# A change to a kernel

A Trainium2 kernel in raw Bass. Each change is traced through the code before it is run; then its result is given, and at the end why.

## The inputs

From the reference program:

~~~python
D_MODEL = 1024
BATCH = 1
SEQ = 256
DEPTH = 4
N_MIXERS = 3
N_LAYERS_A = (DEPTH + 2) // 3
N_LAYERS_B = (DEPTH + 1) // 3
N_LAYERS_C = DEPTH // 3
DEEPNORM_ALPHA = (2.0 * DEPTH) ** 0.25
DEEPNORM_BETA = (8.0 * DEPTH) ** -0.25
LN_EPS = 1e-5
F32 = jnp.float32
GDN_HEADS = 8
GDN_HEAD_DIM = 128
GDN_WIDTH = GDN_HEADS * GDN_HEAD_DIM
GDN_CONV = 5
GDN_CHUNK = 64
GDN_IN = 4 * GDN_WIDTH + 4 * GDN_HEADS
ATT_HEADS = 16
ATT_KV_HEADS = 4
ATT_HEAD_DIM = 64
ATT_GROUP = ATT_HEADS // ATT_KV_HEADS
ATT_WINDOW = 128
ATT_QBLOCK = 128
ATT_KSPAN = ATT_QBLOCK + 2 * ATT_WINDOW
ATT_IN = (ATT_HEADS + 2 * ATT_KV_HEADS) * ATT_HEAD_DIM
REL_BUCKETS = 32
REL_MAX_DIST = 128
POOL_WINDOWS = (2, 4, 8, 16)
POOL_GROUPS = len(POOL_WINDOWS)
POOL_GROUP_DIM = D_MODEL // POOL_GROUPS
N_EXPERTS = 16
N_EXPERT_GROUPS = 4
EXPERTS_PER_GROUP = N_EXPERTS // N_EXPERT_GROUPS
TOP_K = 2
EXPERT_DIM = 512
MOE_BLOCK = 256
kernel_name = "hybrid_gdn_swa_pool_moe_encoder"
~~~

The reference program's inputs, by name, type and shape:

~~~text
x: float32 [1, 256, 1024]
a_w_in: float32 [2, 1024, 4128]
a_conv: float32 [2, 5, 3072]
a_A_log: float32 [2, 2, 8]
a_dt_bias: float32 [2, 2, 8]
a_norm_w: float32 [2, 128]
a_w_out: float32 [2, 1024, 1024]
b_w_in: float32 [1, 1024, 1536]
b_sink: float32 [1, 16]
b_w_out: float32 [1, 1024, 1024]
rel_bias: float32 [32, 16]
c_w_in: float32 [1, 1024, 1024]
c_w_group: float32 [1, 4, 256, 256]
c_scale: float32 [1, 1024]
c_w_out: float32 [1, 1024, 1024]
router_w: float32 [1024, 16]
router_b: float32 [16]
moe_w_gate: float32 [4, 16, 1024, 512]
moe_w_up: float32 [4, 16, 1024, 512]
moe_w_down: float32 [4, 16, 512, 1024]
ln_g: float32 [4, 2, 1024]
ln_b: float32 [4, 2, 1024]
~~~

## The kernel

This version passes the check below. Parts that the changes do not touch are left out, as marked.

~~~python
import concourse.bass as bass
from concourse import mybir
from contextlib import ExitStack
F32 = mybir.dt.float32
I32 = mybir.dt.int32
U8 = mybir.dt.uint8
ALU = mybir.AluOpType
ACT = mybir.ActivationFunctionType
AX = mybir.AxisListType
P = 128
D = 1024
SEQ = 256
NT = SEQ // P
NC = D // P
HALF = 512
DEPTH = 4
# ... lines 17 to 29 left out
LEVELS = 7
# ... lines 31 to 42 left out
    def at(self, n):
        return self.base + n
    def close(self, n):
        self.base += n
def bc(ap, axis, n):
    dims = [list(x) for x in ap.ap]
    dims.insert(axis, [0, n])
    return bass.AP(ap.tensor, ap.offset, dims)
# ... lines 51 to 54 left out
        self.nc, self.ctx, self.ins = nc, ctx, ins
# ... lines 56 to 60 left out
        self.WD = [sb(f"WD{b}", [P, NF, D]) for b in range(2)]
# ... lines 62 to 66 left out
        self.C = sb("C", [P, CONST_COLS])
        self.MASK = sb("MASK", [P, LEVELS * 6 * P], U8)
        self.small = sb("small", [P, 440])
        self.maxcnt = sb("maxcnt", [P, 1], I32)
        self.bank = [ctx.enter_context(nc.psum_tensor(f"bank{i}", [P, HALF], F32)) for i in range(8)]
        c = self.C
        self.ident = c[:, 0:128]
        self.alphaI = c[:, 128:256]
        self.tri = c[:, 256:512]
        self.big = c[:, 512:896]
# ... lines 77 to 83 left out
    def sem(self, name):
        if name not in self.sems:
            self.sems[name] = Sem(self.nc, self.ctx, name)
        return self.sems[name]
CONST_COLS = 1344
def load_inputs(k, first_loads):
    nc, ins = k.nc, k.ins
    with nc.Block() as block:
        loaded, turned = k.sem("in_loaded"), k.sem("in_turned")
        router = k.sem("router_loaded")
        @block.sync
        def _(sp):
            sp.dma_start(k.X[:], ins["x"][0].rearrange("(t p) d -> p t d", p=P)).then_inc(loaded.h, 16)
            sp.dma_start(k.C[:], ins["const_f"]).then_inc(loaded.h, 16)
            first_loads(sp)
            sp.dma_start(k.RW[:], ins["router_w"].rearrange("(k p) e -> p k e", p=P)).then_inc(router.h, 16)
            sp.dma_start(k.RB[:], bass.AP(ins["router_b"].tensor, 0, [[0, P], [1, NE]])).then_inc(router.h, 16)
            for j, name in enumerate(("ln_g", "ln_b")):
                sp.dma_start(k.norms_raw[64 * j:64 * j + 64, :], ins[name].rearrange("l w (c p) -> (l w c) p", p=P)) \
                    .then_inc(k.sem("norms_loaded").h, 16)
        @block.tensor
        def _(pe):
            pe.wait_ge(loaded.h, 32)
            transpose_x(k, k.X, [turned] * NT)
        @block.scalar
        def _(act):
            for c in range(NC // 2):
                act.wait_ge(turned.h, NT)
                nc.scalar.copy(k.XT[:, 2 * c:2 * c + 2, :], k.bank[4 + c][:, :])
        loaded.close(32)
        turned.close(NT)
# ... lines 115 to 126 left out
def load_down(k, eng, layer, e, to, loaded):
    w = k.ins["moe_w_down"].rearrange("l e a b -> (l e) a b")[bass.ds(layer * NE + e, 1)]
    eng.dma_start(to[:, :, :], w.rearrange("o (k p) n -> p (o k) n", p=P)).then_inc(loaded.h, 16)
# ... lines 130 to 132 left out
def prefetch_first_pair(k, eng, layer):
    for b in range(2):
        load_gate_up(k, eng, layer, b, k.WGU[b], k.sem(f"gu_loaded{b}"))
        load_down(k, eng, layer, b, k.WD[b], k.sem(f"wd_loaded{b}"))
def prefetch_third(k, eng, layer):
    gu, wd = third_buffers(k)
    load_gate_up(k, eng, layer, 2, gu, k.sem("third_gu_loaded"))
    for b in range(2):
        load_down(k, eng, layer, 2 + b, wd[b], k.sem("third_wd_loaded0" if b == 0 else "third_wd_loaded1"))
def load_norm(k, eng, layer, which):
# ... lines 143 to 148 stand in the diff
    stats = k.small[:, 0:24]
    mv = k.small[:, 24:28]
    rstd = k.small[:, 28:30]
    shifted = k.small[:, 30:31]
    XN = k.SC[:, 0:2048].rearrange("p (t n) -> p t n", t=NT)
    column = lambda shift, c: k.LNT[:, 64 * shift + (2 * layer + which) * NC + c:64 * shift + (2 * layer + which) * NC + c + 1]
    with nc.Block() as block:
        ln_loaded, var_ready, sqrt_done, scale_ready, xn_ready, x_ready, turned, xt_ready, stored, chain = (
# ... lines 157 to 169 left out
        def _(dve):
            n = [0]
            def link(ins):
                n[0] += 1
                ins.then_inc(chain.h, 1)
                dve.wait_ge(chain.h, chain.at(n[0]))
            for t in range(NT):
                for h in range(2):
                    nc.vector.bn_stats(stats[:, 12 * t + 6 * h:12 * t + 6 * h + 6], k.bank[2 * t + h][:, :]).then_inc(chain.h, 1)
                    n[0] += 1
            dve.wait_ge(chain.h, chain.at(n[0]))
# ... lines 181 to 185 left out
            nc.vector.scalar_tensor_tensor(shifted, mv[:, 0:1], -1.0, rstd[:, 0:1], ALU.mult, ALU.mult).then_inc(scale_ready.h, 1)
            for h in range(2):
                last_one = nc.vector.tensor_scalar(XN[:, 1, h * HALF:(h + 1) * HALF], k.bank[2 + h][:, :], mv[:, 2:3],
                                                   rstd[:, 1:2], ALU.subtract, ALU.mult)
            last_one.then_inc(xn[1].h, 1)
            dve.wait_ge(ln_loaded.h, ln_loaded.at(32))
            for t in range(NT):
                dve.wait_ge(xn[t].h, xn[t].at(1))
                link(nc.vector.tensor_tensor(k.X[:, t, :], XN[:, t, :], gain, ALU.mult))
                nc.vector.tensor_tensor(k.X[:, t, :], k.X[:, t, :], shift, ALU.add).then_inc(x_ready.h, 1)
# ... lines 196 to 201 stand in the diff
            for h in range(2):
                ins = nc.scalar.activation(XN[:, 0, h * HALF:(h + 1) * HALF], k.bank[h][:, :], ACT.Identity, bias=shifted, scale=rstd[:, 0:1])
            ins.then_inc(xn[0].h, 1)
            if not last:
                act.wait_ge(turned.h, turned.at(NT))
# ... lines 207 to 217 stand in the diff
                    pe.wait_ge(xt_ready.h, xt_ready.at(c + 1))
                    for t in range(NT):
                        nc.tensor.matmul(k.bank[t][:, 0:NE], k.XT[:, c, t * P:(t + 1) * P], k.RW[:, c, :],
# ... lines 221 to 266 left out
def route(k, layer):
    nc = k.nc
    T = moe_tables(k)
# ... lines 270 to 275 left out
    with nc.Block() as block:
        scored, masked, placed, chain = (k.sem(n) for n in (
            "scored", "masked", "placed", "route_chain"))
        @block.tensor
        def _(pe):
# ... lines 281 to 284 left out
            nc.tensor.matmul(k.bank[6][:, 0:NE], k.strict, m[:, 0, :], start=True, stop=True)
            nc.tensor.matmul(k.bank[6][:, NE:2 * NE], k.ones, m[:, 0, :], start=True, stop=False)
# ... lines 287 to 292 stand in the diff
                last = nc.scalar.activation(score[:, t * NE:(t + 1) * NE], k.bank[t][:, 0:NE], ACT.Sigmoid)
            last.then_inc(scored.h, 1)
        @block.vector
        def _(dve):
            n = [0]
            def link(ins):
                n[0] += 1
                ins.then_inc(chain.h, 1)
                dve.wait_ge(chain.h, chain.at(n[0]))
            def rank(values, groups, out):
# ... lines 303 to 306 left out
                nc.vector.tensor_tensor(g3, bc(v, 2, 4), bc(v, 3, 4), ALU.is_gt).then_inc(chain.h, 1)
# ... lines 308 to 322 left out
            nc.vector.tensor_tensor(mask.rearrange("p (g i) -> p g i", i=4), top.rearrange("p (g i) -> p g i", i=4),
                                    bc(gtop, 2, 4), ALU.mult).then_inc(masked.h, 1)
# ... lines 325 to 328 left out
            link(nc.vector.tensor_tensor(T["gate"], gated.rearrange("p (t e) -> p t e", t=NT), bc(den, 2, NE), ALU.mult))
# ... lines 330 to 339 left out
class ExpertLoop:
    def __init__(self, k, pre, third=False):
        self.k, self.T = k, moe_tables(k)
# ... lines 343 to 348 left out
        self.silu_done = s("silu_done")
# ... lines 350 to 357 left out
        self.wd_loaded = [k.sem("wd_loaded0"), k.sem("wd_loaded1")]
# ... lines 359 to 378 left out
        k, T = self.k, self.T
# ... lines 380 to 402 left out
        k, T = self.k, self.T
# ... lines 404 to 433 left out
    def copy_xg(self, act, n, half):
        act.wait_ge(self.gathered.h, self.gathered.at(2 * n + half + 1))
        self.k.nc.scalar.copy(self.T["XG"][:, 4 * half:4 * half + 4, :].rearrange("p c s -> p (c s)"),
                              self.k.bank[4][:, :]).then_inc(self.xg_ready.h, 1)
    def silu(self, act, n, b):
        act.wait_ge(self.up_done[b].h, self.up_done[b].at(n + 1))
        self.k.nc.scalar.activation(self.T["H"], self.k.bank[6][:, 0:256], ACT.Silu).then_inc(self.silu_done.h, 1)
# ... lines 441 to 445 left out
    def select(self, dve, n, pair):
        k, T = self.k, self.T
        k.nc.vector.tensor_copy(T["own"], T["both"][:, :, bass.ds(2 * pair, 2)]).then_inc(self.one_hot.h, 1)
# ... lines 449 to 455 left out
    def hidden(self, dve, n, b):
        dve.wait_ge(self.silu_done.h, self.silu_done.at(2 * n + b + 1))
        self.k.nc.vector.tensor_tensor(self.T["H"], self.T["H"], self.k.bank[6][:, 256:512], ALU.mult).then_inc(self.h_ready.h, 1)
# ... lines 459 to 480 left out
def experts(k, layer, next_loads=None):
# ... lines 482 to 550 left out
def experts_overflow(k, layer):
# ... lines 552 to 556 left out
    def over_passes(eng, step, before=None):
# ... lines 558 to 615 left out
def project_and_close(k, WO, w_sem, w_count, layer, loads=None):
# ... lines 617 to 625 left out
def pool_first_loads(k, j):
# ... lines 627 to 632 left out
def pool_mixer(k, j, layer):
# ... lines 634 to 639 left out
    W = SEQ + 2 * EDGE
    buf = [k.SC[:, 1024 + 544 * i:1568 + 544 * i].rearrange("p (c w) -> p c w", c=2) for i in range(3)]
    scale = k.small[:, 330:338]
    mix = k.WD[1].rearrange("p f n -> p (f n)")[:, 0:2048].rearrange("p (c t) -> p c t", c=NC)
    w_in, w_out = k.sem("mix_in_loaded"), k.sem("mix_out_loaded")
    with nc.Block() as block:
        side, u_done, padded, chain, mixed, grouped = (k.sem(n) for n in (
# ... lines 647 to 655 left out
            load_down(k, sp, layer, 0, k.WD[0], k.sem("wd_loaded0"))
# ... lines 657 to 681 left out
        def _(dve):
            n = [0]
            def link(ins):
                n[0] += 1
                ins.then_inc(chain.h, 1)
                dve.wait_ge(chain.h, chain.at(n[0]))
# ... lines 688 to 691 left out
            for g, win in enumerate(POOL):
# ... lines 693 to 696 left out
                a, back, fore, lo, hi = u, 1, 0, 1, W
                to, half = 1, 1
                while True:
# ... lines 700 to 706 left out
                    lo, hi = lo + back, hi - fore
# ... lines 708 to 719 left out
def attention_first_loads(k, j):
# ... lines 721 to 724 left out
def attention(k, j, layer):
# ... lines 726 to 816 left out
    with nc.Block() as block:
        head_ready, scores_done, maxed, probs_raw, probs_ready, turned, pt_ready, o_done, o_ready, chain = (
# ... lines 819 to 888 left out
        def _(dve):
            with dve.Fori(0, KVH // 2) as i:
# ... lines 891 to 899 left out
                def link(ins):
                    signal(ins)
                    dve.wait_ge(chain.h, chain.at(PER * i + count[0]))
                def maxima(u):
# ... lines 904 to 910 left out
                    nc.vector.tensor_tensor(es, nmx, sink, ALU.subtract).then_inc(maxed.h, 1)
# ... lines 912 to 919 left out
                def keep(u):
                    g, pr, t = place(u)
                    dve.wait_ge(o_done.h, o_done.at(UNITS * i + u + 1))
# ... lines 923 to 944 left out
SYS = 8
FIRST = [(r, x, 4 * r + 2 * x + r) for r in range(2) for x in range(2)]
SECOND = [(r, x, 4 * r + 2 * x + 1 - r) for r in range(2) for x in range(2)]
def gdn_first_loads(k, j):
    def go(sp):
        T = gdn_tiles(k)
        side = k.sem("gdn_side_loaded")
        sp.dma_start(T["GW"], k.ins["a_w_in"][j][:, 4 * D:4 * D + 32].rearrange("(c p) n -> p c n", p=P)).then_inc(side.h, 16)
        for name, tile, n in (("a_A_log", T["alog"], 16), ("a_dt_bias", T["dt"], 16)):
            sp.dma_start(tile, bass.AP(k.ins[name].tensor, j * n, [[0, P], [1, n]])).then_inc(side.h, 16)
        sp.dma_start(T["taps_raw"], bass.AP(k.ins["a_conv"].tensor, j * TAPS * 3 * D, [[P, TAPS * 3 * GH], [1, P]])).then_inc(side.h, 16)
        for x in range(2):
            load_head(k, sp, j, x, x)
    return go
# ... lines 959 to 998 left out
    T = gdn_tiles(k)
    w = k.ins["a_w_in"][j]
    for part in range(3):
        eng.dma_start(T["WH"][x][:, :, part, :], w[:, bass.ds(part * D + h * P, P)].rearrange("(c p) n -> p c n", p=P)) \
           .then_inc(k.sem(f"gdn_head_loaded{x}").h, 16)
def gdn_gates(k, j):
    nc = k.nc
    T = gdn_tiles(k)
# ... lines 1007 to 1011 left out
    with nc.Block() as block:
        side, gates_done, shifted, soft, betas, g_ready, sums_done, taps_turned, chain, achain = (
# ... lines 1014 to 1016 left out
        def _(sp):
            sp.dma_start(T["NW"], bass.AP(k.ins["a_norm_w"].tensor, j * P, [[0, P], [1, P]])).then_inc(w_in.h, 16)
            if j == 0:
                sp.dma_start(k.staged, k.ins["const_mask"]).then_inc(k.sem("mask_loaded").h, 16)
            sp.dma_start(T["WZ"], k.ins["a_w_in"][j][:, 3 * D:4 * D].rearrange("(c p) n -> p c n", p=P)).then_inc(w_in.h, 16)
        @block.tensor
        def _(pe):
# ... lines 1024 to 1029 left out
            nc.tensor.transpose(k.bank[5][:, 0:120], T["taps_raw"], k.ident[0:120, 0:120]).then_inc(taps_turned.h, 1)
            for piece in project_head(k, pe, 0, 0, (4, 3)):
                piece()
            if j == 0:
                pe.wait_ge(k.sem("norms_loaded").h, 32)
                nc.tensor.transpose(k.bank[2][:, 0:P], k.norms_raw, k.ident).then_inc(k.sem("norms_turned").h, 1)
# ... lines 1036 to 1044 left out
        def _(act):
            n = [0]
            def link(ins):
                n[0] += 1
                ins.then_inc(achain.h, 1)
                act.wait_ge(achain.h, achain.at(n[0]))
# ... lines 1051 to 1053 left out
            nc.scalar.activation(tmp2, tmp2, ACT.Ln, bias=1.0).then_inc(soft.h, 1)
            nc.scalar.activation(T["alog"], T["alog"], ACT.Exp).then_inc(soft.h, 1)
            nc.scalar.activation(inner(q(2)), by_chunk(k.bank[7][:, 0:64])[:, :, 16:32], ACT.Exp, scale=-1.0).then_inc(soft.h, 1)
            act.wait_ge(betas.h, betas.at(2))
            nc.scalar.activation(q(3), q(1), ACT.Exp).then_inc(soft.h, 1)
            nc.scalar.activation(q(5), q(5), ACT.Exp).then_inc(soft.h, 1)
            achain.close(n[0])
        @block.vector
        def _(dve):
            n = [0]
            def link(ins):
                n[0] += 1
                ins.then_inc(chain.h, 1)
                dve.wait_ge(chain.h, chain.at(n[0]))
            dve.wait_ge(gates_done.h, gates_done.at(1))
            link(nc.vector.tensor_tensor(by_chunk(tmp), by_chunk(k.bank[7][:, 0:64])[:, :, 0:16], bc(T["dt"], 1, NT), ALU.add))
            nc.vector.scalar_tensor_tensor(tmp2, tmp, -1.0, tmp, ALU.mult, ALU.max).then_inc(shifted.h, 1)
            dve.wait_ge(soft.h, soft.at(3))
            link(nc.vector.scalar_tensor_tensor(tmp, tmp, 0.0, tmp2, ALU.max, ALU.add))
            nc.vector.scalar_tensor_tensor(inner(q(0)), by_chunk(tmp), -1.0, bc(T["alog"], 1, NT), ALU.mult, ALU.mult).then_inc(g_ready.h, 1)
# ... lines 1074 to 1081 left out
            nc.vector.tensor_tensor(inner(q(5)), by_chunk(k.bank[6][:, 32:64]), inner(q(1)), ALU.subtract).then_inc(betas.h, 1)
# ... lines 1083 to 1093 left out
def project_head(k, pe, p, x, banks=(7, 6)):
    T = gdn_tiles(k)
    head, pads = k.sem(f"gdn_head_loaded{x}"), k.sem("gdn_pad_ready")
    def piece(i):
        def go():
            part, half = i // 2, i % 2
# ... lines 1100 to 1110 left out
def gdn_heads(k, j, layer):
    nc = k.nc
    T = gdn_tiles(k)
    PADt, CV, QK, N, VB, own = T["PAD"], T["CV"], T["T"], T["N"], T["VB"], T["own"]
    mm = lambda ap, n: ap[:, n * P:(n + 1) * P]
# ... lines 1116 to 1124 left out
    def picked_one(ap, n, level, odd):
# ... lines 1126 to 1128 left out
        return bass.AP(a.tensor, a.offset + start, [list(a.ap[0]), [2 * s, P // (2 * s)], [1, s]])
    def compact(ap, level):
        return ap.rearrange("p (b s) -> p b s", s=1 << level)
    def mask(level, r, odd):
        lo = (3 * level + r + odd) * 256
        return compact(k.MASK[:, lo:lo + 256], level)
# ... lines 1135 to 1141 stand in the diff
    LV = LEVELS - 1
    with nc.Block() as block:
        def wait(eng, name, p, per=1, nth=None):
            eng.wait_ge(s[name].h, s[name].at(per * p + (per if nth is None else nth)))
        def over_pairs(eng, prologue, body):
# ... lines 1147 to 1152 left out
        def _(sp):
# ... lines 1154 to 1164 left out
            wait(sp, "z_done", PAIRS - 1)
            load_gate_up(k, sp, layer, 1, k.WGU[1], k.sem("gu_loaded1"))
        @block.gpsimd
        def _(pool):
            def eyes(p):
                if not isinstance(p, int) or p > 0:
                    wait(pool, "vb_done", p - 1)
                nc.gpsimd.tensor_copy(T["X"].rearrange("p (m n) -> p m n", m=SYS), bc(k.ident, 1, SYS))
                nc.gpsimd.tensor_copy(T["XT"].rearrange("p (m n) -> p m n", m=SYS), bc(k.ident, 1, SYS)).then_inc(s["eye_ready"].h, 1)
            for p in range(PAIRS):
# ... lines 1175 to 1180 stand in the diff
                        t = i // 4
                        if i == 0:
                            if nxt is not None:
                                pe.wait_ge(s["pad_ready"].h, s["pad_ready"].at(2 * (2 * nxt + 2)))
                            else:
                                wait(pe, "z_ready", p - 1)
# ... lines 1187 to 1189 left out
                        if i == 7:
                            last.then_inc(s["z_done"].h, 1)
                    return go
                return [piece(i) for i in range(8)]
            def body(p, nxt, nxt2):
                late = project_head(k, pe, nxt, 1) if nxt is not None else []
                early = project_head(k, pe, nxt2, 0) if nxt2 is not None else []
                gate = project_z(p, nxt)
                def fill(pieces, count=1):
# ... lines 1199 to 1220 stand in the diff
                        for c in range(NT):
                            if x == 1 and part == 0 and c == 0:
                                wait(pe, "dd_ready", p, 3, 1)
# ... lines 1224 to 1229 stand in the diff
                        nc.tensor.matmul(mm(k.bank[x], c), qk(x, 1, c), qk(x, 1, c), start=True, stop=True)
# ... lines 1231 to 1236 stand in the diff
                last.then_inc(s["nmT_done"].h, 1)
                fill(late, 1)
                fill(gate, 1 if nxt is None else 0)
                wait(pe, "mt_ready", p)
                group = lambda r: range(4 * r, 4 * r + 4)
                for l in range(1, LEVELS):
                    for r in range(2):
                        wait(pe, "x_ready", p, 2 * LV, 2 * l - 1 + r)
# ... lines 1245 to 1248 left out
                    for r in range(2):
                        wait(pe, "t1_ready", p, 2 * LV, 2 * l - 1 + r)
                        wait(pe, "xt_ready", p, 2 * LEVELS, 2 * l - 1 + r)
                        if l < LV:
                            for n in group(r):
                                last = nc.tensor.matmul(k.bank[3 * r + 1][:, n % 4 * 64:n % 4 * 64 + 64], mm(T["XT"], n), picked_one(T["D"], n, l, 0), start=True, stop=True)
                            last.then_inc(s["p1_done"].h, 1)
                        for n in group(r):
                            last = nc.tensor.matmul(k.bank[3 * r + 2][:, n % 4 * 64:n % 4 * 64 + 64], mm(T["D"], n), picked_one(T["XT"], n, l, 1), start=True, stop=True)
                        last.then_inc(s["p2_done"].h, 1)
# ... lines 1259 to 1262 left out
                if nxt2 is not None:
                    wait(pe, "z_ready", p)
# ... lines 1265 to 1280 left out
                last.then_inc(s["vb_done"].h, 1)
                fill(early, 1)
                wait(pe, "vn_ready", p)
                for x in range(2):
                    for c in range(NT):
                        for r in range(2):
# ... lines 1287 to 1298 stand in the diff
            def pads(p, x):
                f = 2 * p + x
                act.wait_ge(s[f"proj_done{x}"].h, s[f"proj_done{x}"].at(p + 1))
                if not (isinstance(p, int) and p == 0):
                    act.wait_ge(s["conv_done"].h, s["conv_done"].at(f - 1))
                qk_bank, v_bank = (4, 3) if isinstance(p, int) and f == 0 else (7, 6)
                nc.scalar.copy(PADt[x][:, 0:2, 2:258], k.bank[qk_bank][:, :].rearrange("p (j n) -> p j n", j=2)).then_inc(s["pad_ready"].h, 1)
                nc.scalar.copy(PADt[x][:, 2, 2:258], k.bank[v_bank][:, 0:SEQ]).then_inc(s["pad_ready"].h, 1)
            def silus(p):
# ... lines 1308 to 1331 stand in the diff
                nc.scalar.copy(QK[:, 0:512], k.bank[2][:, :])
                nc.scalar.copy(QK[:, 512:1024], k.bank[3][:, :]).then_inc(s["nt_ready"].h, 1)
                wait(act, "dd_ready", p, 3, 3)
                nc.scalar.activation(T["AQ"], T["AQ"], ACT.Exp).then_inc(s["decay_ready"].h, 1)
# ... lines 1336 to 1340 left out
                for l in range(1, LEVELS):
                    for r in range(2):
                        wait(act, "t1_done", p, 2 * LV, 2 * l - 1 + r)
                        nc.scalar.copy(picked(T["D"], r, l, 0), compact(k.bank[3 * r][:, 0:256], l)).then_inc(s["t1_ready"].h, 1)
                wait(act, "z_done", p)
                if not (isinstance(p, int) and p == 0):
                    wait(act, "pair_done", p - 1)
                nc.scalar.activation(T["ZT"], k.bank[6][:, :], ACT.Silu).then_inc(s["z_ready"].h, 1)
                wait(act, "s_done", p)
# ... lines 1350 to 1369 stand in the diff
            def convolve(p, x):
                f = 2 * p + x
                base = CF * f
                def begin():
                    if not (isinstance(f, int) and f == 0):
# ... lines 1375 to 1392 left out
                def end():
                    dve.wait_ge(s["front_chain"].h, s["front_chain"].at(base + CF))
                    nc.vector.memset(k.small[:, 400 + x:401 + x], 0.0).then_inc(s["conv_done"].h, 1)
                return [begin] + [tap(t) for t in range(TAPS)] + [end]
# ... lines 1397 to 1402 stand in the diff
                steps = []
                if nxt is not None:
                    steps = convolve(nxt, 0) + convolve(nxt, 1)
# ... lines 1406 to 1409 left out
                def link(ins):
                    n[0] += 1
                    ins.then_inc(s["chain"].h, 1)
                    dve.wait_ge(s["chain"].h, s["chain"].at(CB * p + n[0]))
                carried = [0]
# ... lines 1415 to 1445 stand in the diff
                    x, c = m // 2 % 2, m % 2
                    last = nc.vector.scalar_tensor_tensor(mm(T["NM"], m), mm(T["NM"], m), scalar(6, m), mm(k.bank[x], c), ALU.mult, ALU.mult)
                last.then_inc(s["nm_ready"].h, 1)
                wait(dve, "decay_ready", p, 2, 2)
                for x in range(2):
                    a = T["AQ"].rearrange("p (r x n) -> p r x n", r=2, x=2)[:, :, x, :]
# ... lines 1452 to 1456 left out
                for r in range(2):
                    nc.vector.copy_predicated(picked(T["X"], r, 0, 0), mask(0, r, 0), picked(T["NM"], r, 0, 0)).then_inc(s["x_ready"].h, 1)
# ... lines 1459 to 1462 left out
                for l in range(1, LEVELS):
                    ahead(1 if l == 1 else 3)
                    for r in range(2):
                        if l < LV:
                            wait(dve, "p1_done", p, 2 * LV - 2, 2 * l - 1 + r)
                            carry()
                            nc.vector.copy_predicated(picked(T["X"], r, l, 0), mask(l, r, 0), compact(k.bank[3 * r + 1][:, 0:256], l)).then_inc(s["x_ready"].h, 1)
                        wait(dve, "p2_done", p, 2 * LV, 2 * l - 1 + r)
# ... lines 1471 to 1481 left out
                    nc.vector.tensor_copy(pair_of(T["NM"], r, True), src)
# ... lines 1483 to 1488 left out
                wait(dve, "vb_done", p)
                for r in range(2):
                    last = nc.vector.tensor_copy(pair_of(T["NM"], r, False), k.bank[1][:, 256 * r:256 * r + 256].rearrange("p (x n) -> p x n", x=2))
                last.then_inc(s["vn_ready"].h, 1)
                for i, (r, x, m) in enumerate(SECOND):
                    last = nc.vector.tensor_scalar(mm(T["O"], 2 * x + m % 2), mm(k.bank[0], i), scalar(3, m), None, ALU.mult)
                last.then_inc(s["os_ready"].h, 1)
                wait(dve, "os_ready", p)
# ... lines 1497 to 1508 stand in the diff
                        z = T["Z"][:, c, bass.ds((2 * p + x) * P, P)]
                        last = nc.vector.scalar_tensor_tensor(z, mm(T["O"], i), T["oss"][:, i:i + 1], mm(T["ZT"], 2 * c + x), ALU.mult, ALU.mult)
                last.then_inc(s["pair_done"].h, 1)
                n[0] += 1
                nc.vector.memset(k.small[:, 439:440], 0.0).then_inc(s["chain"].h, 1)
                assert n[0] == CB
            def prologue():
# ... lines 1516 to 1519 left out
                nc.vector.memset(T["D"], 0.0)
# ... lines 1521 to 1523 left out
                dve.wait_ge(w_in.h, w_in.at(32))
                if j == 0:
# ... lines 1526 to 1531 stand in the diff
        w_in.close(32)
        s["front_chain"].close(CF * GH)
# ... lines 1534 to 1540 stand in the diff
def deltanet(k, j, layer):
    nc = k.nc
    T = gdn_tiles(k)
    gdn_gates(k, j)
    gdn_heads(k, j, layer)
    w_out = k.sem("mix_out_loaded")
    turned, copied = k.sem("gdn_out_turned"), k.sem("gdn_out_copied")
    with nc.Block() as block:
        @block.sync
        def _(sp):
            load_norm(k, sp, layer, 0)
            load_down(k, sp, layer, 1, k.WD[1], k.sem("wd_loaded1"))
        @block.tensor
        def _(pe):
            residual(k)
            for t in range(NT):
                for c in range(NC):
                    last = nc.tensor.transpose(k.bank[4 + c // 2][:, (c % 2) * SEQ + t * P:(c % 2) * SEQ + t * P + P],
                                               T["Z"][:, t, c * P:(c + 1) * P], k.ident)
            last.then_inc(turned.h, 1)
            pe.wait_ge(copied.h, copied.at(4))
            pe.wait_ge(w_out.h, w_out.at(32))
            for t in range(NT):
                for h in range(2):
                    for c in range(NC):
                        rows = k.M[:, 1024 * c:1024 * c + 1024] if c < 6 else T["WO2"][:, 1024 * (c - 6):1024 * (c - 5)]
                        nc.tensor.matmul(k.bank[2 * t + h][:, :], k.XT[:, c, t * P:(t + 1) * P], rows[:, h * HALF:(h + 1) * HALF],
                                         start=False, stop=(c == NC - 1), skip_group_check=True)
        @block.scalar
        def _(act):
            act.wait_ge(turned.h, turned.at(1))
            for c in range(NC // 2):
                nc.scalar.copy(k.XT[:, 2 * c:2 * c + 2, :], k.bank[4 + c][:, :]).then_inc(copied.h, 1)
    turned.close(1)
    copied.close(4)
    w_out.close(32)
def encoder_kernel(nc, ins):
    ctx = ExitStack()
    with ctx:
        k = Core(nc, ctx, ins)
        mixer_loads = [gdn_first_loads, attention_first_loads, pool_first_loads]
        mixers = [deltanet, attention, pool_mixer]
        load_inputs(k, mixer_loads[0](k, 0))
        for layer in range(DEPTH):
            mixers[layer % 3](k, layer // 3, layer)
            def more_loads(sp):
                if layer % 3 == 0:
                    load_down(k, sp, layer, 0, k.WD[0], k.sem("wd_loaded0"))
                prefetch_third(k, sp, layer)
            norm(k, layer, 0, more_loads=more_loads)
            route(k, layer)
            following = layer + 1
            experts(k, layer, mixer_loads[following % 3](k, following // 3) if following < DEPTH else None)
            experts_overflow(k, layer)
            norm(k, layer, 1, last=(layer == DEPTH - 1))
def _constants():
    import numpy as np
    i = np.arange(128)
    f = np.zeros((128, 1344), np.float32)
    shares = np.zeros((4, 256), np.float32)
    f[:, 0:128] = np.eye(128)
# ... lines 1602 to 1614 left out
    for w, win in enumerate((2, 4, 8, 16)):
        lo, hi = np.clip(pos - win // 2, 0, 256), np.clip(pos + win - win // 2, 0, 256)
# ... lines 1617 to 1641 left out
    arrays, ins = {}, {}
# ... lines 1643 to 1647 left out
        ins[name] = nc.dram_tensor(name, a.shape, mb.dt.from_np(a.dtype), kind="ExternalInput").ap()
# ... lines 1649 to 1653 left out
~~~

## The check

Each version is built for the chip and then run in the instruction-level simulator with its race detector on. The run must end, and the outputs must be finite and agree with the reference within bounds. A version can fail by a data race, a semaphore race, a deadlock, NaN or inf, wrong values, a read of memory that it has not written, or a refusal by the build. The simulator fills memory that was never written with NaN and refuses most reads of bytes that still belong to an earlier tile.

## Change 1, to the kernel above

~~~diff
--- before.py
+++ after.py
@@ -143,6 +143,11 @@
     for j, name in enumerate(("ln_g", "ln_b")):
         row = k.ins[name][layer, which]
         eng.dma_start(k.LN[:, j * D:(j + 1) * D], bass.AP(row.tensor, row.offset, [[0, P], [1, D]])).then_inc(k.sem("ln_loaded").h, 16)
+def keep_clock(k, n):
+    for _ in range(n):
+        k.nc.tensor.matmul(k.bank[7][:, :], k.ident, k.C[:, 0:HALF], start=True, stop=True)
+def warm_table(k, function):
+    k.nc.scalar.activation(k.small[:, 31:32], k.ident[:, 0:1], function)
 def norm(k, layer, which, last=False, more_loads=None):
     nc = k.nc
     gain, shift = k.LN[:, 0:D], k.LN[:, D:2 * D]
@@ -196,6 +201,7 @@
             chain.close(n[0])
         @block.scalar
         def _(act):
+            warm_table(k, ACT.Sqrt)
             act.wait_ge(var_ready.h, var_ready.at(2))
             nc.scalar.activation(rstd, mv.rearrange("p (t q) -> p t q", q=2)[:, :, 1], ACT.Sqrt).then_inc(sqrt_done.h, 2)
             act.wait_ge(scale_ready.h, scale_ready.at(1))
@@ -207,11 +213,14 @@
                 for c in range(NC):
                     nc.scalar.activation(k.XT[:, c, :], k.bank[4 + c // 2][:, (c % 2) * SEQ:(c % 2 + 1) * SEQ], ACT.Identity,
                                          bias=column(1, c), scale=column(0, c)).then_inc(xt_ready.h, 1)
+                if which == 0:
+                    warm_table(k, ACT.Sigmoid)
         @block.tensor
         def _(pe):
             if not last:
+                keep_clock(k, 7)
                 transpose_x(k, XN, [turned] * NT, lambda t: pe.wait_ge(xn[t].h, xn[t].at(1)))
-            if which == 0:
+            if which == 0 and not last:
                 if layer == 0:
                     pe.wait_ge(k.sem("router_loaded").h, 32)
                 for c in range(NC):
@@ -287,6 +296,7 @@
             nc.tensor.matmul(k.bank[6][:, NE:2 * NE], k.strict, m[:, 1, :], start=False, stop=True)
             nc.tensor.matmul(k.bank[6][:, 2 * NE:3 * NE], k.ones, m[:, 0, :], start=True, stop=False)
             nc.tensor.matmul(k.bank[6][:, 2 * NE:3 * NE], k.ones, m[:, 1, :], start=False, stop=True).then_inc(placed.h, 1)
+            keep_clock(k, 4)
         @block.scalar
         def _(act):
             for t in range(NT):
@@ -1135,7 +1145,7 @@
     names = ("own_ready", "tr_done", "rn_ready", "norm_ready", "vb_ready", "grow_done", "nt_done", "nt_ready", "dd_ready",
              "decay_ready", "kk_done", "nm_ready", "nmT_done", "mt_ready", "aq_ready", "eye_ready", "x_ready", "xt_ready",
              "t1_done", "t1_ready", "p1_done", "p2_done", "va_done", "va_ready", "s_done", "s_ready", "ks_done", "r_ready",
-             "vb_done", "vn_ready", "o_done", "os_ready", "of_ready", "on_ready", "pair_done", "z_done", "z_ready", "chain", "act_chain",
+             "vb_done", "vn_ready", "o_done", "os_ready", "of_ready", "on_ready", "pair_done", "z_done", "z_ready", "act_front", "dve_front", "chain", "act_chain",
              "proj_done0", "proj_done1", "pad_ready", "conv_done", "silu_done", "front_chain")
     s = {n: k.sem("gdn_" + n) for n in names}
     CF = 1 + 3 * TAPS
@@ -1175,6 +1185,22 @@
                 eyes(p)
         @block.tensor
         def _(pe):
+            def front(p):
+                wait(pe, "silu_done", p, 2)
+                if not (isinstance(p, int) and p == 0):
+                    wait(pe, "os_ready", p - 1)
+                for x in range(2):
+                    for part in range(3):
+                        for c in range(NT):
+                            out = k.bank[x][:, part * SEQ + c * P:part * SEQ + (c + 1) * P] if part < 2 else mm(k.bank[5], 2 * x + c)
+                            last = nc.tensor.transpose(out, CV[x][:, part, c * P:(c + 1) * P], k.ident)
+                last.then_inc(s["tr_done"].h, 1)
+                wait(pe, "own_ready", p)
+                for n in range(SYS):
+                    a = scalar(0, n)
+                    row = bass.AP(a.tensor, a.offset, [list(a.ap[0]), [0, P]])
+                    last = nc.tensor.matmul(mm(k.bank[4 - n // 4], n % 4), row, k.tri[:, (n // 4) * P:(n // 4 + 1) * P], start=True, stop=True)
+                last.then_inc(s["grow_done"].h, 1)
             def project_z(p, nxt):
                 def piece(i):
                     def go():
@@ -1199,22 +1225,9 @@
                     for _ in range(count):
                         if pieces:
                             pieces.pop(0)()
-                wait(pe, "silu_done", p, 2)
-                if not (isinstance(p, int) and p == 0):
-                    wait(pe, "os_ready", p - 1)
-                for x in range(2):
-                    for part in range(3):
-                        for c in range(NT):
-                            out = k.bank[x][:, part * SEQ + c * P:part * SEQ + (c + 1) * P] if part < 2 else mm(k.bank[5], 2 * x + c)
-                            last = nc.tensor.transpose(out, CV[x][:, part, c * P:(c + 1) * P], k.ident)
-                last.then_inc(s["tr_done"].h, 1)
-                wait(pe, "own_ready", p)
-                for n in range(SYS):
-                    a = scalar(0, n)
-                    row = bass.AP(a.tensor, a.offset, [list(a.ap[0]), [0, P]])
-                    last = nc.tensor.matmul(mm(k.bank[4 - n // 4], n % 4), row, k.tri[:, (n // 4) * P:(n // 4 + 1) * P], start=True, stop=True)
-                last.then_inc(s["grow_done"].h, 1)
                 fill(late, 2)
+                if nxt is None:
+                    fill(gate, 2)
                 wait(pe, "norm_ready", p)
                 for x in range(2):
                     for part in range(2):
@@ -1224,6 +1237,8 @@
                             last = nc.tensor.transpose(k.bank[2 + x][:, part * SEQ + c * P:part * SEQ + (c + 1) * P], norm_qk(x, part, c), k.ident)
                 last.then_inc(s["nt_done"].h, 1)
                 fill(late, 1)
+                if nxt is None:
+                    fill(gate, 1)
                 wait(pe, "nt_ready", p)
                 for x in range(2):
                     for c in range(NT):
@@ -1231,6 +1246,8 @@
                         last = nc.tensor.matmul(mm(k.bank[x], 2 + c), qk(x, 1, c), qk(x, 0, c), start=True, stop=True)
                 last.then_inc(s["kk_done"].h, 1)
                 fill(late, 2)
+                if nxt is None:
+                    fill(gate, 2)
                 wait(pe, "nm_ready", p)
                 for n in range(SYS):
                     last = nc.tensor.transpose(mm(k.bank[2 + n // 4], n % 4), mm(T["NM"], n), k.ident)
@@ -1287,12 +1304,15 @@
                             n = 4 * r + 2 * x + c
                             last = nc.tensor.matmul(mm(k.bank[2], 2 * x + c), mm(T["AQ"], n), mm(T["NM"], n), start=(r == 0), stop=(r == 1))
                 last.then_inc(s["o_done"].h, 1)
+                if nxt is not None:
+                    front(nxt)
                 fill(early, 2)
             def prologue():
                 for q, x in ((0, 1), (1, 0)):
                     for piece in project_head(k, pe, q, x):
                         piece()
                 pe.wait_ge(w_in.h, w_in.at(32))
+                front(0)
             over_pairs(pe, prologue, body)
         @block.scalar
         def _(act):
@@ -1308,24 +1328,21 @@
                 for x in range(2):
                     act.wait_ge(s["conv_done"].h, s["conv_done"].at(2 * p + x + 1))
                     nc.scalar.activation(CV[x], CV[x], ACT.Silu).then_inc(s["silu_done"].h, 1)
-            def body(p, nxt, nxt2):
+            def front(p):
                 n = [0]
-                CA = 5
                 def link(ins):
                     n[0] += 1
-                    ins.then_inc(s["act_chain"].h, 1)
-                    act.wait_ge(s["act_chain"].h, s["act_chain"].at(CA * p + n[0]))
+                    ins.then_inc(s["act_front"].h, 1)
+                    act.wait_ge(s["act_front"].h, s["act_front"].at(2 * p + n[0]))
                 wait(act, "tr_done", p)
                 for x in range(2):
                     for i in range(4):
                         last = nc.scalar.activation(mm(T["junk"], i), mm(k.bank[x], i), ACT.Square, accum_out=T["ss"][:, 4 * x + i:4 * x + i + 1])
-                    if x == 0:
-                        link(last)
-                link(last)
+                    link(last)
                 ss = T["ss"].rearrange("p (x j c) -> p x j c", x=2, j=2)
-                nc.scalar.activation(ss[:, :, 0, :], ss[:, :, 0, :], ACT.Ln, bias=P * 1e-6, scale=float(P))
-                link(nc.scalar.activation(ss[:, :, 1, :], ss[:, :, 1, :], ACT.Ln, bias=1e-6))
-                nc.scalar.activation(T["ss"], T["ss"], ACT.Exp, scale=-0.5).then_inc(s["rn_ready"].h, 1)
+                nc.scalar.activation(ss[:, :, 0, :], ss[:, :, 0, :], ACT.Sqrt, bias=P * 1e-6, scale=float(P))
+                nc.scalar.activation(ss[:, :, 1, :], ss[:, :, 1, :], ACT.Sqrt, bias=1e-6).then_inc(s["rn_ready"].h, 1)
+            def body(p, nxt, nxt2):
                 wait(act, "dd_ready", p, 3, 2)
                 nc.scalar.activation(T["NM"], T["NM"], ACT.Exp, scale=-1.0).then_inc(s["decay_ready"].h, 1)
                 wait(act, "nt_done", p)
@@ -1350,20 +1367,22 @@
                 nc.scalar.copy(T["S"], k.bank[4][:, :]).then_inc(s["s_ready"].h, 1)
                 if nxt is not None:
                     silus(nxt)
+                if nxt is not None:
+                    front(nxt)
                 wait(act, "of_ready", p)
                 for i in range(4):
                     last = nc.scalar.activation(mm(T["junk"], i), mm(T["O"], i), ACT.Square, accum_out=T["oss"][:, i:i + 1])
-                link(last)
-                link(nc.scalar.activation(T["oss"], T["oss"], ACT.Ln, bias=1e-6, scale=1.0 / P))
-                nc.scalar.activation(T["oss"], T["oss"], ACT.Exp, scale=-0.5).then_inc(s["on_ready"].h, 1)
+                last.then_inc(s["act_chain"].h, 1)
+                wait(act, "act_chain", p)
+                nc.scalar.activation(T["oss"], T["oss"], ACT.Sqrt, bias=1e-6, scale=1.0 / P).then_inc(s["on_ready"].h, 1)
                 if nxt2 is not None:
                     pads(nxt2, 0)
-                assert n[0] == CA
             def prologue():
                 pads(0, 0)
                 pads(0, 1)
                 silus(0)
                 pads(1, 0)
+                front(0)
             over_pairs(act, prologue, body)
         @block.vector
         def _(dve):
@@ -1397,6 +1416,38 @@
             def pick_own(p):
                 nc.vector.tensor_copy(own.rearrange("p (i e) -> p i e", e=4), T["GS"].rearrange("p (i e) -> p i e", e=16)
                                       [:, :, bass.ds(4 * p, 4)]).then_inc(s["own_ready"].h, 1)
+            def front(p):
+                n = [0]
+                def link_front(ins):
+                    n[0] += 1
+                    ins.then_inc(s["dve_front"].h, 1)
+                    dve.wait_ge(s["dve_front"].h, s["dve_front"].at(2 * p + n[0]))
+                wait(dve, "own_ready", p)
+                wait(dve, "grow_done", p)
+                for half, b in ((1, 3), (0, 4)):
+                    ins = nc.vector.tensor_tensor(T["D"][:, 512 * half:512 * half + 512].rearrange("p (m n) -> p m n", m=4),
+                                                  k.bank[b][:, :].rearrange("p (m n) -> p m n", m=4),
+                                                  bc(own[:, SYS + 4 * half:SYS + 4 * half + 4], 2, P), ALU.subtract)
+                    if half:
+                        ins.then_inc(s["dd_ready"].h, 1)
+                link_front(ins)
+                r4 = lambda ap: ap.rearrange("p (r m n) -> p r m n", r=2, m=4)
+                both = lambda lo: bc(k.big[:, lo:lo + 2 * P].rearrange("p (r n) -> p r n", r=2), 2, 4)
+                nc.vector.tensor_tensor(r4(T["NM"]), r4(T["D"]), both(0), ALU.add).then_inc(s["dd_ready"].h, 1)
+                nc.vector.tensor_tensor(r4(T["AQ"]), r4(T["D"]), both(P), ALU.subtract).then_inc(s["dd_ready"].h, 1)
+                wait(dve, "tr_done", p)
+                for r in range(2):
+                    last = nc.vector.tensor_tensor(VB[:, 512 * r:512 * r + 512].rearrange("p (m n) -> p m n", m=4),
+                                                   k.bank[5][:, :].rearrange("p (m n) -> p m n", m=4),
+                                                   bc(own[:, 2 * SYS + 4 * r:2 * SYS + 4 * r + 4], 2, P), ALU.mult)
+                last.then_inc(s["vb_ready"].h, 1)
+                wait(dve, "rn_ready", p)
+                link_front(nc.vector.reciprocal(T["ss"], T["ss"]))
+                for x in range(2):
+                    last = nc.vector.tensor_tensor(N[:, 512 * x:512 * x + 512].rearrange("p (m n) -> p m n", m=4),
+                                                   k.bank[x][:, :].rearrange("p (m n) -> p m n", m=4),
+                                                   bc(T["ss"][:, 4 * x:4 * x + 4], 2, P), ALU.mult)
+                last.then_inc(s["norm_ready"].h, 1)
             def body(p, nxt, nxt2):
                 n = [0]
                 CB = 3
@@ -1415,31 +1466,6 @@
                 def carry():
                     carried[0] += 1
                     nc.vector.memset(k.small[:, 401 + carried[0]:402 + carried[0]], 0.0)
-                wait(dve, "own_ready", p)
-                wait(dve, "grow_done", p)
-                for half, b in ((1, 3), (0, 4)):
-                    ins = nc.vector.tensor_tensor(T["D"][:, 512 * half:512 * half + 512].rearrange("p (m n) -> p m n", m=4),
-                                                  k.bank[b][:, :].rearrange("p (m n) -> p m n", m=4),
-                                                  bc(own[:, SYS + 4 * half:SYS + 4 * half + 4], 2, P), ALU.subtract)
-                    if half:
-                        ins.then_inc(s["dd_ready"].h, 1)
-                link(ins)
-                r4 = lambda ap: ap.rearrange("p (r m n) -> p r m n", r=2, m=4)
-                both = lambda lo: bc(k.big[:, lo:lo + 2 * P].rearrange("p (r n) -> p r n", r=2), 2, 4)
-                nc.vector.tensor_tensor(r4(T["NM"]), r4(T["D"]), both(0), ALU.add).then_inc(s["dd_ready"].h, 1)
-                nc.vector.tensor_tensor(r4(T["AQ"]), r4(T["D"]), both(P), ALU.subtract).then_inc(s["dd_ready"].h, 1)
-                wait(dve, "tr_done", p)
-                for r in range(2):
-                    last = nc.vector.tensor_tensor(VB[:, 512 * r:512 * r + 512].rearrange("p (m n) -> p m n", m=4),
-                                                   k.bank[5][:, :].rearrange("p (m n) -> p m n", m=4),
-                                                   bc(own[:, 2 * SYS + 4 * r:2 * SYS + 4 * r + 4], 2, P), ALU.mult)
-                last.then_inc(s["vb_ready"].h, 1)
-                wait(dve, "rn_ready", p)
-                for x in range(2):
-                    last = nc.vector.tensor_tensor(N[:, 512 * x:512 * x + 512].rearrange("p (m n) -> p m n", m=4),
-                                                   k.bank[x][:, :].rearrange("p (m n) -> p m n", m=4),
-                                                   bc(T["ss"][:, 4 * x:4 * x + 4], 2, P), ALU.mult)
-                last.then_inc(s["norm_ready"].h, 1)
                 wait(dve, "kk_done", p)
                 wait(dve, "decay_ready", p, 2, 1)
                 for m in range(SYS):
@@ -1497,12 +1523,15 @@
                 if nxt is not None:
                     pick_own(nxt)
                 ahead(14)
+                wait(dve, "o_done", p)
+                nc.vector.tensor_tensor(T["O"], T["O"], k.bank[2][:, :], ALU.add).then_inc(s["of_ready"].h, 1)
+                if nxt is not None:
+                    front(nxt)
                 wait(dve, "z_ready", p)
                 zt = T["ZT"].rearrange("p (m n) -> p m n", n=P)
                 link(nc.vector.tensor_tensor(zt, zt, bc(T["NW"], 1, 4), ALU.mult))
-                wait(dve, "o_done", p)
-                nc.vector.tensor_tensor(T["O"], T["O"], k.bank[2][:, :], ALU.add).then_inc(s["of_ready"].h, 1)
                 wait(dve, "on_ready", p)
+                link(nc.vector.reciprocal(T["oss"], T["oss"]))
                 for x in range(2):
                     for c in range(NT):
                         i = 2 * x + c
@@ -1526,6 +1555,7 @@
                     dve.wait_ge(k.sem("mask_loaded").h, 16)
                     nc.vector.tensor_copy(k.MASK.rearrange("p (g i s) -> p g i s", i=4, s=64),
                                           bc(k.staged.rearrange("p (g s) -> p g s", s=64), 2, 4))
+                front(0)
             over_pairs(dve, prologue, body)
         for x in range(2):
             heads[x].close(48 * PAIRS)
@@ -1534,7 +1564,7 @@
         for name, per in (("pad_ready", 2), ("silu_done", 1), ("conv_done", 1)):
             s[name].close(per * GH)
         per_pair = {"dd_ready": 3, "decay_ready": 2, "x_ready": 2 * LV, "xt_ready": 2 * LEVELS, "t1_done": 2 * LV,
-                    "t1_ready": 2 * LV, "p1_done": 2 * LV - 2, "p2_done": 2 * LV, "chain": 3, "act_chain": 5}
+                    "t1_ready": 2 * LV, "p1_done": 2 * LV - 2, "p2_done": 2 * LV, "chain": 3, "act_front": 2, "dve_front": 2}
         for name in names:
             if name not in ("front_chain", "pad_ready", "silu_done", "conv_done"):
                 s[name].close(per_pair.get(name, 1) * PAIRS)
~~~

### Trace

1. The diff in order.
 - New `keep_clock` (PE matmuls into bank 7 from `ident` and `C[:, 0:512]`) and `warm_table` (ACT writes `small[:, 31:32]`).
 - `norm`: a Sqrt warm-up, a Sigmoid warm-up, 7 clock matmuls, `and not last`.
 - `route`: 4 clock matmuls after `placed`.
 - `names` gains `act_front` and `dve_front`.
 - PE: `front(p)` is taken out of `body`, called in the prologue and as `front(nxt)` after `o_done`. Extra `gate` fills when `nxt is None`.
 - ACT: `front`, with Sqrt in place of Ln/Exp. The `oss` chain uses `act_chain` once.
 - DVE: `front` with a reciprocal on `ss`. The z multiply moves behind it, and `oss` gets a reciprocal.
 - `per_pair`: `act_chain` falls to the default 1; the two front semaphores get 2.

2. Clock matmuls in `norm`. Could bank 7 still have a reader from an earlier block? `load_inputs` has ACT copy banks 4 to 7 into `XT` with no increment, and later blocks use `XT`, so the end of a Block must order the engines. Inside `norm`, `transpose_x` fills banks 4 to 7 on the same PE queue afterwards, and ACT reads them only after `turned.at(NT)`. The PSUM page of the Trainium skill says matmuls complete in program order, and `first_mm` clears only its own bank, so sums held in banks 0 to 3 survive. Operands are the loaded constants, 512 fp32 columns, one bank. This closes.

3. Clock matmuls in `route`. They write bank 7; the printed lines of that block use banks 0, 1 and 6. Lines 308 to 339 are partly left out. `placed` is raised by the matmul before them, so no count moves.

4. `warm_table`. Column 31 lies beside `shifted` (30:31) and `rstd` (28:30), without overlap. Two writes happen in one norm: between them ACT increments `sqrt_done`, DVE answers with `scale_ready`, and ACT waits, so the first write is complete. The source `ident` is loaded. `which == 0 and not last` changes nothing, since `last` is only passed with `which` 1.

5. Start of `gdn_heads`: can the prologues deadlock? PE projects (0,1) and (1,0), waits `w_in` at 32, then `front(0)` waits `silu_done` at 2. ACT does `pads(0,0)`, `pads(0,1)`, `silus(0)` (which needs DVE's `conv_done` 1 and 2), `pads(1,0)`, then waits `tr_done` at 1. DVE's `front(0)` stands last in its prologue, after the mask copy. It waits `own_ready` and `grow_done`. `pick_own(0)` must lie in the unprinted prologue lines, because the old body already waited `own_ready` at 1 before any pick it made itself. PE needs no result of DVE's `front(0)` within its own `front(0)`, and ACT needs only `tr_done`. There is no cycle.

6. End of a middle body, p=1, nxt=2. DVE: `pick_own(2)`, `ahead(14)` (two lists of 1+5+1 = 7 steps, so convolution 2 is complete), `o_done` at 2, `of_ready`, `front(2)`. PE after `o_done`: `silu_done` at 6, `os_ready` at 2, transposes, `own_ready` at 3, growth matmuls. ACT: S copy, `silus(2)`, `front(2)`, then `of_ready` at 2. `silus(2)` needs only the convolution. DVE waits `z_ready` at 2 after its front; ACT raises that before the S copy. `pads(3,0)` follows the `oss` work and needs only early pieces and finished convolutions. All proceed.

7. PSUM around `front(nxt)`. Bank 0 is last read by the `os` multiply and bank 1 by the `vn` copy; both precede `os_ready`, which PE waits for. Bank 4 holds S, read by ACT before `s_ready`; PE's wait on that name is not printed, but the old front also followed the same PE lines with the same waits. Banks 3 and 5 are last read by DVE, before the `os` multiply, so `os_ready` covers them too. Bank 2 is the suspicious one: `o_done` output is added by DVE, and the next write is the `nt` transpose after `norm_ready` at p+2. That comes from DVE's front, behind the addition in DVE's queue. For pair 0, banks 4 and 3 were read by `pads(0,0)`, which precedes `silu_done`. Closed.

8. SBUF overwritten early by DVE's front: `D`, `NM`, `AQ`, `VB`, `N`. PE's reads of `NM` and `AQ` end with `o_done`, and DVE waits `o_done` and `grow_done(nxt)`. PE's other reads lie earlier in its ordered queue. ACT's `D` copies feed `t1_ready`, which PE consumed. ACT's next `NM` and `AQ` exponentials wait `dd_ready` at 3p+2 and 3p+3. What of tiles sharing storage, such as `junk` or `O` with `N` or `D`? Now `oss` squares overlap `front(nxt)`. The deciding layout, `gdn_tiles`, is left out, so nothing printed shows an overlap.

9. Same-engine chains. ACT: each `x` round links, `act_front` 2p+1 and 2p+2, so the shared `junk` and the accumulated `ss` are complete before the Sqrt. The two Sqrt write disjoint halves, and the ACT queue being strict FIFO per the skill, the second carries `rn_ready`. DVE links the reciprocal (`dve_front` 2p+2) before reading `ss`. ACT's next `ss` write follows `tr_done(nxt)`, behind PE's wait on `norm_ready(p)`. For `oss`, the squares raise `act_chain` to p+1, ACT waits, Sqrt, `on_ready`; DVE's reciprocal is linked and then read. The next `oss` write waits `of_ready(p+1)`, after those DVE reads.

10. Counts. The old `CA` of 5 is x=0, x=1, Ln, squares, Ln, so no hidden link of ACT's body remains. DVE's `CB` of 3 was dd, zt, final memset; it is now zt, reciprocal, memset, so the assertion holds. Closing: `act_chain` 1, both fronts 2, `chain` 3. Each front semaphore has one incrementing engine.

11. Values. sqrt(P·ss + P·1e-6) then reciprocal equals exp(-0.5·ln(...)). The same holds for k and for `oss`. Arguments are at least 1e-6, so no infinity arises. The immediate biases are those of the old Ln calls.

12. Last pair, nxt None. Gate piece 0 waits `z_ready(p-1)`, already due from body p-1, and bank 6 was read by then. Fills of 2, 1, 2, 1 give six pieces before the levels; later fills finish eight and `z_done` rises once. SP's `WGU[1]` load may then start earlier; it is guarded by `z_done`, which covers the reads of `WZ`. Whether other live tiles sit in that buffer is not printed.

13. Weighing: no printed line breaks. The riskiest new access is DVE's early write of `D`/`NM`/`AQ`/`N` for the next pair during the present pair's output norm. `wait(dve, "o_done", p)` and `wait(dve, "grow_done", p)` close it against PE. A tile overlap remains the only doubt. The forecast is a pass.

Verdict before the run: it passes the check (chance of passing: 77 in 100).

### Result

The version passed the check.

## Why change 1 passed

A near version deadlocked:

~~~text
DeadlockException: Deadlock detected!
simulate(): machine quiescent with 40 timeline(s) still parked — deadlock:
  The program has branches, so an instruction said to be still to come may never run.
  Core 0: PE is stuck at I-2600 (Matmult, kernel.py:220): ln_xt_ready (Sem179) is 0 and must be >= 1. Nothin
~~~

From that version to this one (the hunks that bear on the fault; 3 others are left out):

~~~diff
--- before.py
+++ after.py
@@ -208,9 +214,12 @@
                     nc.scalar.activation(k.XT[:, c, :], k.bank[4 + c // 2][:, (c % 2) * SEQ:(c % 2 + 1) * SEQ], ACT.Identity,
                                          bias=column(1, c), scale=column(0, c)).then_inc(xt_ready.h, 1)
+                if which == 0:
+                    warm_table(k, ACT.Sigmoid)
         @block.tensor
         def _(pe):
             if not last:
+                keep_clock(k, 7)
                 transpose_x(k, XN, [turned] * NT, lambda t: pe.wait_ge(xn[t].h, xn[t].at(1)))
-            if which == 0:
+            if which == 0 and not last:
                 if layer == 0:
                     pe.wait_ge(k.sem("router_loaded").h, 32)
@@ -1599,7 +1609,19 @@
     with ctx:
         k = Core(nc, ctx, ins)
-        load_inputs(k, gdn_first_loads(k, 0))
-        deltanet(k, 0, 0)
-        norm(k, 0, 0, last=True)
+        mixer_loads = [gdn_first_loads, attention_first_loads, pool_first_loads]
+        mixers = [deltanet, attention, pool_mixer]
+        load_inputs(k, mixer_loads[0](k, 0))
+        for layer in range(DEPTH):
+            mixers[layer % 3](k, layer // 3, layer)
+            def more_loads(sp):
+                if layer % 3 == 0:
+                    load_down(k, sp, layer, 0, k.WD[0], k.sem("wd_loaded0"))
+                prefetch_third(k, sp, layer)
+            norm(k, layer, 0, more_loads=more_loads)
+            route(k, layer)
+            following = layer + 1
+            experts(k, layer, mixer_loads[following % 3](k, following // 3) if following < DEPTH else None)
+            experts_overflow(k, layer)
+            norm(k, layer, 1, last=(layer == DEPTH - 1))
 def _constants():
     import numpy as np
~~~

The near version's break point is in `norm`. Its PE branch opened with `if which == 0:` and waits `xt_ready.at(c + 1)`; the only printed increments of `xt_ready` are ACT's XT activations, under `if not last:`. The truncated kernel called `norm(k, 0, 0, last=True)`: PE skipped `transpose_x`, ACT skipped the XT writes, yet PE entered the router loop. At c = 0 it needs 1 and nothing raises it. The message says so: PE stuck at I-2600, `ln_xt_ready` is 0 and must be >= 1. The rule, from the code: for the arguments that the callers really pass, a wait must stand under a condition that implies its increment's.

Two of the printed differences each remove this. `if which == 0 and not last` implies ACT's guard, and the restored layer loop passes `last` only with `which` 1. In the full loop the new guard therefore changes no emitted instruction. Restoring only one of the two was not run.

The change's own larger risk is the early `front(nxt)` in `gdn_heads`. `wait(pe, "os_ready", p - 1)` protects banks 0 and 1, and `wait(dve, "o_done", p)` before DVE's front protects `NM` and `AQ`. `link_front` orders the reciprocal on `ss` before its reads. The printed hunks of the near diff do not touch these lines, so the comparison of the two versions does not test them. The simulator pass does not settle a chip run.

The trace in hindsight. The forecast was right. Step 4 meets the near version's fault: `last` is passed only with `which` 1, so the router branch and ACT's XT writes agree. Steps 5 to 12 decide the larger move, and their counts recompute: `silu_done` 6 and `os_ready` 2 at nxt = 2, 14 convolution steps, five old ACT links, three DVE chain increments, six gate pieces before the levels. 

Step 2 inferred that a Block's end orders the engines. Steps 7, 8 and 12 rested on left-out lines: PE's `s_ready` wait, `gdn_tiles`, and what shares the buffer of `WGU[1]`. The pass shows that the checker found no fault there for this run.

To carry over. When a flag such as `last` skips an engine's increments, check that every wait on that semaphore in the other engines stands under a condition that implies the same flag, and list the argument pairs the callers really pass.
